# A change to a kernel

A Trainium2 kernel in raw Bass. Each change is traced through the code before it is run; then its result is given, and at the end why.

## The inputs

From the reference program:

~~~python
D_MODEL = 2048
BATCH = 1
SEQ = 256
DEPTH = 1
ATTN_WIDTH = D_MODEL // 2
CONV_WIDTH = D_MODEL - ATTN_WIDTH
D_MIX = ATTN_WIDTH + CONV_WIDTH
DIFF_HEAD_DIM = 64
N_DIFF_HEADS = ATTN_WIDTH // (2 * DIFF_HEAD_DIM)
CONV_KERNEL = 31
Q_BLOCK = 128
PEER_HEADS = 8
PEER_KEYS = 128
N_EXPERTS = PEER_KEYS * PEER_KEYS
PEER_TOPK = 16
PEER_KEY_DIM = 256
PEER_TOK_BLOCK = 64
EPS = 1e-6
IN_COLS = 3 * ATTN_WIDTH + 2 * CONV_WIDTH
kernel_name = "hybrid_diffattn_conformer_peer_block"
_drawn_inputs = setup_inputs
def setup_inputs(seed: int = 0) -> dict:
    key = jax.random.key(seed)
    ks = jax.random.split(key, 24)
    D = D_MODEL
    f32 = jnp.float32
    nrm = lambda k, shape, s: jax.random.normal(k, shape, f32) * s
    gain = lambda k, shape: 1.0 + nrm(k, shape, 0.05)
    return {
        "x": nrm(ks[0], (BATCH, SEQ, D), 1.0),
        "c": nrm(ks[1], (BATCH, D), 1.0),
        "w_ada": nrm(ks[2], (DEPTH, D, 6 * D), 0.2 * D ** -0.5),
        "b_ada": nrm(ks[3], (DEPTH, 6 * D), 0.01),
        "g_pre_mix": gain(ks[4], (DEPTH, D)),
        "g_post_mix": gain(ks[5], (DEPTH, D)),
        "g_pre_ffn": gain(ks[6], (DEPTH, D)),
        "g_post_ffn": gain(ks[7], (DEPTH, D)),
        "w_in": nrm(ks[8], (DEPTH, D, IN_COLS), D ** -0.5),
        "lambda_q1": nrm(ks[9], (DEPTH, DIFF_HEAD_DIM), 0.1),
        "lambda_k1": nrm(ks[10], (DEPTH, DIFF_HEAD_DIM), 0.1),
        "lambda_q2": nrm(ks[11], (DEPTH, DIFF_HEAD_DIM), 0.1),
        "lambda_k2": nrm(ks[12], (DEPTH, DIFF_HEAD_DIM), 0.1),
        "g_subln": gain(ks[13], (DEPTH, 2 * DIFF_HEAD_DIM)),
        "conv_w": nrm(ks[14], (DEPTH, CONV_KERNEL, CONV_WIDTH), CONV_KERNEL ** -0.5),
        "conv_b": nrm(ks[15], (DEPTH, CONV_WIDTH), 0.01),
        "conv_ln_g": gain(ks[16], (DEPTH, CONV_WIDTH)),
        "conv_ln_b": nrm(ks[17], (DEPTH, CONV_WIDTH), 0.01),
        "w_out": nrm(ks[18], (DEPTH, D_MIX, D), D_MIX ** -0.5),
        "peer_wq": nrm(ks[19], (DEPTH, D, PEER_HEADS * PEER_KEY_DIM), D ** -0.5),
        "peer_k1": nrm(ks[20], (DEPTH, PEER_KEYS, PEER_KEY_DIM // 2), (PEER_KEY_DIM // 2) ** -0.5),
        "peer_k2": nrm(ks[21], (DEPTH, PEER_KEYS, PEER_KEY_DIM // 2), (PEER_KEY_DIM // 2) ** -0.5),
        "peer_u": nrm(ks[22], (DEPTH, N_EXPERTS, D), D ** -0.5),
        "peer_v": nrm(ks[23], (DEPTH, N_EXPERTS, D), (PEER_HEADS * PEER_TOPK) ** -0.5),
    }
def setup_inputs(seed=0):
    import zlib
    import numpy as np
    out = dict(_drawn_inputs(seed))
    spreads = {}
    factors = {'g_pre_mix': 3.672,
     'g_post_mix': 4.355,
     'g_post_ffn': 8.0,
     'lambda_q1': 8.0,
     'lambda_k1': 8.0,
     'lambda_k2': 31.777,
     'g_subln': 5.113,
     'conv_b': 8.0,
     'conv_ln_g': 5.733,
     'conv_ln_b': 8.0,
     'lambda_q2': 2.778}
    for name, (base, spread) in spreads.items():
        noise = np.random.default_rng([zlib.crc32(name.encode()), seed]).standard_normal(out[name].shape)
        drawn = base * np.exp(spread * noise) if base else spread * noise
        out[name] = __import__('jax').numpy.asarray(drawn.astype(out[name].dtype))
    for name, factor in factors.items():
        out[name] = (out[name] * factor).astype(out[name].dtype)
    return out
~~~

## The kernel

This version passes the check below. Parts that the changes do not touch are left out, as marked.

~~~python
from contextlib import ExitStack
import math
import concourse.bass as bass
from concourse import mybir
P = 128
D = 2048
T = 256
KC = D // P
HEADS = 8
HEAD_DIM = 64
TAPS = 31
PAD = TAPS - 1
CONV_CHUNKS = 8
PEER_HEADS = 8
KEYS = 128
# ... lines 16 to 18 left out
SCALE = 1.0 / math.sqrt(HEAD_DIM)
# ... lines 20 to 23 left out
WIDE = 8
UNIT = 1024
UCH = UNIT // P
IN_BLOCKS = 40
BLOCKS = D // P
EXPERT_BLOCKS = KEYS
EARLY = 2 * 2 * PEER_HEADS
def at(i, step, first):
    return first if i is None else i * step + first
STEPS = {"w": 1, "p": 2, "a": 1}
class Phase:
    def __init__(self, before, n, pattern, group=None, row=0, ring=RAW):
        assert len(pattern) % ring == 0
        self.ring, self.before = ring, before
# ... lines 38 to 40 left out
        self.n, self.pattern, self.group, self.row = n, pattern, group, row
        self.u = before.u_end if before else 0
        self.first = {k: before.end[k] if before else 0 for k in "wpa"}
        self.per = len(pattern)
# ... lines 45 to 47 left out
        self.s, self.s_per, self.s_end = (x["w"] + x["p"] for x in (self.first, self.each, self.end))
        self.block = self.s // 2
# ... lines 50 to 57 left out
        ph = self.before
# ... lines 59 to 64 left out
    def done(self, j, i):
        kind = self.pattern[j]
# ... lines 67 to 69 left out
PH_SCALE = Phase(PH_SHIFT, KC // 4, "aaaaaaaa", 1, ring=WIDE)
PH_GLU = Phase(PH_SCALE, BLOCKS // 4, "ppaappaa", 2, ring=WIDE)
PH_CONV = Phase(PH_GLU, BLOCKS // 4, "ppaappaa", 2, PH_GLU.n * 2, WIDE)
PH_QKV = Phase(PH_CONV, (IN_BLOCKS - BLOCKS) // 6, 2 * "ppappapp", 3, ring=WIDE)
PH_ATT = Phase(PH_QKV, (KC - 2 * PH_QKV.n) // 2, "aaaa", 3, PH_QKV.n * 2)
PH_OUT = Phase(PH_ATT, BLOCKS // 2, "wwaawwaa", 4)
PH_WQ = Phase(PH_OUT, BLOCKS // 2, "wwww")
PH_EARLY = Phase(PH_WQ, EARLY // 2, "pppp")
PH_GATE = Phase(PH_EARLY, KC // 2, "wwawwawwawwa", 5)
PH_UP = Phase(PH_GATE, (EXPERT_BLOCKS - EARLY) // 2 - 2 * PH_GATE.n, "wwww")
PH_DOWN = Phase(PH_UP, EXPERT_BLOCKS // 2, "wwww")
# ... lines 81 to 89 left out
def build_block(nc, x, c, w_ada, b_ada, g_vecs, w_in, lambdas, g_subln, conv_w, conv_vecs,
                w_out, peer_wq, peer_keys, peer_u, peer_v, out):
    with ExitStack() as ctx:
        def sb(name, shape, dt=F32):
            return ctx.enter_context(nc.sbuf_tensor(name, shape, dt))
        def sem(name):
            return ctx.enter_context(nc.semaphore(name))
        big = sb("big", [P, KEYS * T])
        routed_v = big[:, :].rearrange("p (i t) -> p i t", t=T)
        routed_by_token = big[:, :].rearrange("p (i t) -> p t i", t=T)
# ... lines 100 to 107 left out
        xT = region(0, KC, T)
        hT = region(4096, KC, T)
        proj = region(8192, IN_BLOCKS, T)
        convT = region(8192, CONV_CHUNKS, T)
        conv_sq = region(10240, CONV_CHUNKS, T)
        mixT = region(8192, KC, T)
        squares = region(12288, KC, T)
        acc_even = region(18432, D)
        acc_odd = region(6144, D)
        head_row = region(20480, HEADS, P)
        head_col = region(21504, HEADS, HEADS)
# ... lines 119 to 125 left out
        conv_v = region(31864, 3, CONV_CHUNKS)
        lam_in = region(31888, 4, HEAD_DIM)
        stat = region(32144, 2, T)
        keysT = region(16384, 2, KEYS)
        rs = region(16640, T)
        o_sq = region(4096, HEADS, T)
        o_rs = region(31888, T)
# ... lines 133 to 158 left out
        ones = sb("ones", [P, P])
# ... lines 160 to 163 left out
        mod = sb("mod", [P, 6, KC])
# ... lines 165 to 167 left out
        sel_T = scratch[:, 0:3 * T].rearrange("p (a b) -> p a b", b=T)
        acc_last = scratch[:, 0:D]
        gel = sb("gel", [P, 2, T])
        def four_rows(v):
            return v.rearrange("p (t k) -> p t k", k=P)
        oh1 = (four_rows(raw[:, 2, 0:512]), four_rows(raw[:, 3, 0:512]), four_rows(scratch[:, 768:1280]),
# ... lines 174 to 179 stand in the diff
        sums = [tiny[:, 16:20], tiny[:, 20:24]]
        rcp = [tiny[:, 24:28], tiny[:, 28:32]]
        ps = ctx.enter_context(nc.psum_tensor("ps", [P, 8, 512], F32))
        x_saved = nc.dram_tensor("x_saved", (P, KC * T), F32, kind="Internal").ap()
        landed = [sem(f"landed{j}") for j in range(WIDE)]
        x_in, small_in = sem("x_in"), sem("small_in")
        hi_ready, lo_ready, split_used, ada_used = (sem("hi_ready"), sem("lo_ready"), sem("split_used"),
                                                    sem("ada_used"))
        lo_pool = sem("lo_pool")
        unit_done = {"w": lo_ready, "p": lo_pool, "a": ada_used}
        gemm_evac = sem("gemm_evac")
        consts, pool = sem("consts"), sem("pool")
        vec, s_first = sem("vec"), sem("s_first")
        sq_ready, ss_ready, var_ready, rs_ready = (sem("sq_ready"), sem("ss_ready"), sem("var_ready"),
                                                   sem("rs_ready"))
        silu_c, mod_sum, mod_ready = sem("silu_c"), sem("mod_sum"), sem("mod_ready")
        t_ready, h_hi, h_made, h_ready = sem("t_ready"), sem("h_hi"), sem("h_made"), sem("h_ready")
        glu_ready, tap = sem("glu_ready"), sem("tap")
        s_ready, s_read, neg_max, exp_done = sem("s_ready"), sem("s_read"), sem("neg_max"), sem("exp_done")
        a_ready, aT_ready, aT_copied = sem("a_ready"), sem("aT_ready"), sem("aT_copied")
        o_ready, o_copied, vt_ready, vt_copied = sem("o_ready"), sem("o_copied"), sem("vt_ready"), sem("vt_copied")
        lam_dots, lam_e = sem("lam_dots"), sem("lam_e")
        conv_stat = sem("conv_stat")
        conv_sq_ready, z_ready, y_ready = sem("conv_sq_ready"), sem("z_ready"), sem("y_ready")
# ... lines 204 to 209 stand in the diff
                                                                 sem("sel_ready"), sem("selT_ready"),
                                                                 sem("selT_copied"))
        oh_ready, gated_act, gated_pool, oh_used = (sem("oh_ready"), sem("gated_act"), sem("gated_pool"),
                                                    sem("oh_used"))
        w_evac, w_early, routed = sem("w_evac"), sem("w_early"), sem("routed")
        at_hi, at_lo, ff_copied, out_ready, out_done = (sem("at_hi"), sem("at_lo"), sem("ff_copied"),
                                                        sem("out_ready"), sem("out_done"))
        ada = w_ada.rearrange("(k p) n -> k p n", p=P)
        N_SMALL = 7
        block = ctx.enter_context(nc.Block())
        def low_part(engine, ph, j, i):
            s = ph.s + ph.nth(j)
            engine.wait_ge(hi_ready, at(i, ph.s_per, s + 1))
            steps = STEPS[ph.pattern[j]]
# ... lines 224 to 228 left out
        def _(sp):
            def slot_free(ph, j, i):
# ... lines 231 to 237 left out
                else:
                    before, place = ph, j - ph.ring + ph.per
                    steps = STEPS[ph.pattern[place]] * ph.each[ph.pattern[place]]
                    count = at(i, steps, ph.done(place, None) - steps)
                sp.wait_ge(unit_done[before.pattern[place]], count)
            def bring(ph, i, w, block0=0):
                for j, kind in enumerate(ph.pattern):
                    nth = ph.nth(j)
                    slot_free(ph, j, i)
                    per, src = (ph.each["a"], ada) if kind == "a" else (ph.s_per, w)
# ... lines 248 to 255 left out
                    if ph is PH_GATE and i is None and j in (2, 3):
                        sp.wait_ge(oh_used, T // 4)
                    sp.dma_start(ring[j % ph.ring], src).then_inc(landed[j % ph.ring], 16)
            for ph, w, block0 in ((PH_SHIFT, None, 0), (PH_SCALE, None, 0), (PH_GLU, w_in, 0),
                                  (PH_CONV, w_in, PH_CONV.block), (PH_QKV, w_in, BLOCKS), (PH_ATT, None, 0), (PH_OUT, w_out, 0),
                                  (PH_WQ, peer_wq, 0), (PH_EARLY, peer_u, 0), (PH_GATE, peer_u, EARLY),
                                  (PH_UP, peer_u, EARLY + 4 * PH_GATE.n), (PH_DOWN, peer_v, 0)):
                bring(ph, None, w, block0)
                with sp.Fori(1, ph.n) as i:
                    bring(ph, i, w, block0)
# ... lines 266 to 272 stand in the diff
        @block.gpsimd
        def _(gp):
            gp.memset(ones[:, :], 1.0).then_inc(consts, 1)
            gp.memset(ident[:, :], 0.0).then_inc(pool, 1)
            gp.wait_ge(pool, 1)
            gp.affine_select(out=ident[:, :], in_=ident[:, :], compare_op=ALU.not_equal, fill=1.0, base=0,
                             pattern=[[-1, P]], channel_multiplier=1).then_inc(consts, 1)
# ... lines 280 to 285 left out
            gp.wait_ge(pool, 3)
            gp.affine_select(out=distm[:, 0:128], in_=distm[:, 0:128], compare_op=ALU.is_ge, fill=FAR, base=0,
                             pattern=[[-1, 128]], channel_multiplier=1).then_inc(consts, 1)
            gp.affine_select(out=distm[:, 128:384], in_=distm[:, 128:384], compare_op=ALU.is_ge, fill=FAR,
                             base=128, pattern=[[-1, 256]], channel_multiplier=1).then_inc(consts, 1)
            gp.memset(head_row, 0.0).then_inc(pool, 1)
            gp.memset(head_col, 0.0).then_inc(pool, 1)
            gp.wait_ge(pool, 5)
            gp.affine_select(out=head_row, in_=head_row, compare_op=ALU.not_equal, fill=1.0, base=0,
                             pattern=[[-1, HEADS], [0, P]], channel_multiplier=1).then_inc(consts, 1)
# ... lines 296 to 313 stand in the diff
            act.dma_start(cT[:, :], c).then_inc(small_in, 16)
            act.dma_start(mod_b[:, :], b_ada).then_inc(small_in, 16)
            act.dma_start(gv[:, :, :], g_vecs).then_inc(small_in, 16)
            act.dma_start(gsub[:, :], g_subln).then_inc(small_in, 16)
            act.dma_start(conv_wt, conv_w).then_inc(small_in, 16)
            act.dma_start(conv_v, conv_vecs).then_inc(small_in, 16)
            act.dma_start(lam_in, lambdas.partition_broadcast(P)).then_inc(small_in, 16)
            act.wait_ge(small_in, 16 * N_SMALL)
            act.activation(cT[:, :], cT[:, :], ACT.Silu).then_inc(silu_c, 1)
            act.wait_ge(x_in, 16)
            act.activation(squares, xT, ACT.Square).then_inc(sq_ready, 1)
# ... lines 325 to 338 left out
            def hi(ph, j, i):
                s = ph.s + ph.nth(j)
                act.wait_ge(landed[j % ph.ring], ph.landed(j, i))
                if s >= 2 or i is not None:
                    act.wait_ge(split_used, at(i, ph.s_per, s - 1))
                act.activation(w_hi[:, s % 2, :], ring[j % ph.ring], ACT.Copy).then_inc(hi_ready, 1)
            def chunk(buf, b0, i, per):
                if i is None:
                    return buf[:, b0, :]
                return buf[:, bass.ds(i * per + b0, 1), :].rearrange("p o t -> p (o t)")
            def whole(b0, i, per):
                act.wait_ge(split_used, at(i, 2 * per, 2 * b0 + 2))
            def evac(buf, first_block):
                def put(b0, i, per):
                    whole(b0, i, per)
                    act.activation(chunk(buf, b0 - first_block, i, per), ps[:, b0 % 2, 0:T], ACT.Copy)\
                        .then_inc(gemm_evac, 1)
                return put
# ... lines 357 to 383 left out
            def exps(h):
                act.wait_ge(neg_max, h + 1)
                for m in range(2):
                    for qb, (a, b) in enumerate(((0, 128), (128, 384))):
                        done = act.activation(probs[:, h % 2, m, a:b], probs[:, h % 2, m, a:b], ACT.Exp,
                                              bias=mx[h % 2][:, 2 * m + qb:2 * m + qb + 1], scale=SCALE,
# ... lines 390 to 393 left out
            for h in range(HEADS):
# ... lines 395 to 397 left out
                act.activation(aT[:, h % 2, :], ps[:, 0, 0:384], ACT.Copy).then_inc(aT_copied, 1)
                act.wait_ge(o_ready, h + 1)
                act.activation(oT[:, h, :], ps[:, 1, 0:T], ACT.Copy).then_inc(o_copied, 1)
                if h + 2 < HEADS:
                    exps(h + 2)
                act.wait_ge(o_copied, h + 1)
                act.activation(o_sq[:, h, :], oT[:, h, :], ACT.Square).then_inc(o_sq_ready, 1)
# ... lines 405 to 435 stand in the diff
                    hi(PH_OUT, j, None)
            mix_out(PH_OUT.block, None, 1)
            run(PH_OUT, mix_out, start=1)
# ... lines 439 to 445 stand in the diff
            root(3)
            modulated(3, KC)
            to_q = evac(mixT, PH_WQ.block)
            run(PH_WQ, to_q, first=True)
            to_q(PH_EARLY.block - 1, None, 1)
            for n in range(8):
                act.wait_ge(sc_ready, n + 1)
                act.activation(s_all[:, 2 * n:2 * n + 2, :], ps[:, 2 + n % 2, :].rearrange("p (a b) -> p a b", a=2),
                               ACT.Copy).then_inc(sc_copied, 1)
            def gelu_stays(b0, i, per):
                whole(b0, i, per)
                act.activation(chunk(routed_v, b0 - B_UP, i, per), ps[:, b0 % 2, 0:T], ACT.Gelu)\
                    .then_inc(gemm_evac, 1)
            act.wait_ge(x2_saved, 16)
            run(PH_EARLY, gelu_stays, first=True)
            gelu_stays(PH_GATE.block - 1, None, 1)
            act.wait_ge(gate_in, 1)
# ... lines 463 to 477 stand in the diff
                    put_weights(None, j - 2)
                gated(None, j)
            with act.Fori(1, T // 16) as i:
# ... lines 481 to 485 left out
            def gelu(b0, i, per):
                whole(b0, i, per)
                rel = b0 - PH_GATE.block
                if rel >= 2 or i is not None:
                    act.wait_ge(routed, at(i, per, rel - 1))
                act.activation(gel[:, b0 % 2, :], ps[:, b0 % 2, 0:T], ACT.Gelu).then_inc(gemm_evac, 1)
            act.wait_ge(w_early, T // 4)
# ... lines 493 to 495 left out
            def down(i):
                for j in range(4):
                    if j % 2 == 0:
                        act.wait_ge(split_used, at(i, 4, PH_DOWN.s + j - 2))
                        act.activation(a_hi[:, j // 2, :], chunk(routed_v, j // 2, i, 2), ACT.Copy)\
# ... lines 501 to 513 stand in the diff
        def _(pe):
            def sum_squares(counts):
                for kc in range(KC):
                    pe.wait_ge(sq_ready, counts[kc])
                    done = pe.matmul(ps[:, 7, 0:T], ones[:, :], squares[:, kc, :], start=kc == 0, stop=kc == KC - 1)
                done.then_inc(ss_ready, 1)
            def modulation(group):
                acc = (acc_even, acc_odd, acc_even, acc_odd, acc_even, acc_last)[group]
                for dc in range(KC):
                    done = pe.matmul(ps[:, 6, group * KC + dc:group * KC + dc + 1], acc[:, dc * P:(dc + 1) * P],
                                     ones[:, 0:1], start=True, stop=True)
                done.then_inc(mod_sum, 1)
            def product(ph, n, i, chunks=None):
                b = ph.block + n
                if b >= 2 or i is not None:
                    pe.wait_ge(gemm_evac, at(i, ph.s_per // 2, b - 1))
                for half in range(2):
                    place = ph.halves(n)[half]
                    steps = STEPS[ph.pattern[place]]
                    for k in range(UCH):
                        kc = half * UCH + k
# ... lines 535 to 564 left out
            def scores(h):
# ... lines 566 to 568 left out
                for m in range(2):
                    r = slice(64 * m, 64 * m + 64)
                    bank = 2 + 2 * (h % 2) + m
# ... lines 572 to 584 left out
                done.then_inc(vt_ready, 1)
            def over_channels(src, ready):
                pe.wait_ge(*ready)
                for ch in range(CONV_CHUNKS):
# ... lines 589 to 594 stand in the diff
                if h >= 1:
                    pe.wait_ge(aT_copied, h)
                for j in range(3):
                    done = pe.transpose(ps[:, 0, j * P:(j + 1) * P], probs[:, h % 2, 0, j * P:(j + 1) * P],
# ... lines 599 to 606 left out
                pe.matmul(ps[:, 1, 128:256], v_tok[:, 2 * h, :], aT[:, h % 2, 128:256], start=True, stop=False)
                pe.matmul(ps[:, 1, 128:256], v_tok[:, 2 * h + 1, :], aT[:, h % 2, 256:384], start=False,
                          stop=True).then_inc(o_ready, 1)
                if h == 0:
# ... lines 611 to 626 stand in the diff
                                 o_rs[0:HEADS, :], start=True, stop=True)
                if h % 2:
                    done.then_inc(o_spread, 1)
            def mix_sum(b, i):
                pe.wait_ge(sq_ready, at(i, 2, b + 2))
# ... lines 632 to 663 left out
                    done = pe.transpose(ps[:, 2 + n // 2, (n % 2) * T + tt * P:(n % 2) * T + (tt + 1) * P],
                                        flat[:, tt * P:(tt + 1) * P], ident[:, :])
            done.then_inc(selT_ready, 1)
            def weights(i, j):
# ... lines 668 to 674 stand in the diff
                done.then_inc(oh_used, 1)
            pe.wait_ge(selT_copied, 1)
            for j in range(4):
                weights(None, j)
            with pe.Fori(1, T // 16) as i:
# ... lines 680 to 685 left out
            def down(i):
                for j in range(4):
                    blk = j // 2
                    if j % 2 == 0:
                        pe.wait_ge(at_lo, at(i, 2, blk + 1))
                    pe.wait_ge(lo_ready, PH_DOWN.done(j, i))
                    for k in range(UCH):
                        dt = (j % 2) * UCH + k
                        for n, (w, a) in enumerate(((w_hi, a_hi), (w_hi, a_lo), (w_lo, a_hi))):
                            done = pe.matmul(ps[:, dt // 2, (dt % 2) * T:(dt % 2 + 1) * T],
                                             w[:, j % 2, k * P:(k + 1) * P], a[:, blk, :],
                                             start=i is None and blk == 0 and n == 0 and dt % 2 == 0,
                                             stop=False, skip_group_check=True)
                    done.then_inc(split_used, 1)
            pe.wait_ge(gemm_evac, B_END)
            pe.wait_ge(mod_ready, 4)
            down(None)
            with pe.Fori(1, PH_DOWN.n) as i:
                down(i)
            pe.wait_ge(ff_copied, 8)
            sum_squares([KC + 6 + kc // 2 for kc in range(KC)])
        @block.vector
        def _(dve):
            count = [0]
            def link(ins):
                count[0] += 1
                ins.then_inc(vec, 1)
                dve.wait_ge(vec, count[0])
            def bcast_t(v, n=KC):
                return v[:, None, :].to_broadcast([P, n, T])
            def inverse_variance(bank, n, dst, done):
                link(dve.tensor_scalar(dst, bank, 1.0 / n, EPS, ALU.mult, ALU.add))
                dve.reciprocal(dst, dst).then_inc(done, 1)
            dve.wait_ge(small_in, 16 * N_SMALL)
# ... lines 720 to 727 left out
            def ada_step(ph, j, i, acc):
                nth, unit = ph.nth(j), ring[j % ph.ring]
                dve.wait_ge(landed[j % ph.ring], ph.landed(j, i))
                dst = acc[:, (nth % 2) * UNIT:(nth % 2 + 1) * UNIT]
                if i is None and ph.row == 0 and nth < 2:
                    dve.tensor_scalar(dst, unit, cT[:, 0:1], None, ALU.mult).then_inc(ada_used, 1)
                    return
                dve.wait_ge(ada_used, at(i, ph.each["a"], ph.first["a"] + nth - 1))
                kc = at(i, ph.each["a"] // 2, ph.row + nth // 2)
                dve.scalar_tensor_tensor(dst, unit, cT[:, bass.ds(kc, 1)], dst, ALU.mult, ALU.add)\
                    .then_inc(ada_used, 1)
            def sums_of(ph, acc):
                for j in range(ph.per):
                    ada_step(ph, j, None, acc)
                with dve.Fori(1, ph.n) as i:
                    for j in range(ph.per):
# ... lines 744 to 749 stand in the diff
                link(dve.tensor_tensor(mod[:, a:b, :], ps[:, 6, a * KC:b * KC].rearrange("p (a b) -> p a b", b=KC),
                                       mod_b[:, a * KC:b * KC].rearrange("p (a b) -> p a b", b=KC), ALU.add))
            def scaled(group, g):
                dve.scalar_tensor_tensor(mod[:, group, :], mod[:, group, :], 1.0, gv[:, g, :], ALU.add, ALU.mult)\
                    .then_inc(mod_ready, 1)
            def modulated(scale, n_t, n_h):
                def t(kc):
                    dve.scalar_tensor_tensor(hT[:, kc, :], xT[:, kc, :], mod[:, scale, kc:kc + 1], rs, ALU.mult,
                                             ALU.mult).then_inc(t_ready, 1)
                for kc in range(3):
                    t(kc)
                for kc in range(KC):
                    dve.wait_ge(h_made, n_t + kc + 1)
# ... lines 763 to 768 left out
            inverse_variance(ps[:, 7, 0:T], D, rs, var_ready)
            sums_of(PH_SCALE, acc_odd)
            mod_add(0, 2, mod_sum, 2)
            scaled(1, 0)
# ... lines 773 to 780 stand in the diff
                        ada_step(ph, j, i, acc)
            def glu(first, i):
                dve.wait_ge(gemm_evac, at(i, 2, 2 * first + 2))
                pair = [proj[:, bass.ds(at(i, 2, 2 * first + k), 1), :].rearrange("p o t -> p (o t)")
                        for k in range(2)]
                dst = upad[:, bass.ds(at(i, 1, first), 1), PAD:PAD + T].rearrange("p o t -> p (o t)")
                dve.tensor_tensor(dst, pair[0], pair[1], ALU.mult).then_inc(glu_ready, 1)
# ... lines 788 to 813 left out
            with dve.Fori(1, PH_CONV.n) as i:
                mixed(PH_CONV, i, acc_even)
                glu(PH_GLU.n - 1, i)
# ... lines 817 to 825 stand in the diff
                    if kind == "a":
                        ada_step(PH_QKV, j, i, acc_odd)
                    for step in steps[j * len(steps) // PH_QKV.per:(j + 1) * len(steps) // PH_QKV.per]:
# ... lines 829 to 831 left out
            dve.wait_ge(glu_ready, CONV_CHUNKS)
            with dve.Fori(1, PH_QKV.n) as i:
                qkv(i)
            def head_scores(h):
# ... lines 836 to 838 left out
                for m in range(2):
                    done = dve.scalar_tensor_tensor(probs[:, h % 2, m, :], distm, -SLOPES[h] / SCALE,
# ... lines 841 to 850 left out
            def head_combine(h):
# ... lines 852 to 858 left out
                for qb, (a, b) in enumerate(((0, 128), (128, 384))):
                    done = dve.scalar_tensor_tensor(p[:, 0, a:b], p[:, 0, a:b], r[:, qb:qb + 1], p[:, 1, a:b],
# ... lines 861 to 870 left out
            for h in range(HEADS):
                head_combine(h)
                for j in range(3 * h, min(3 * h + 3, PH_ATT.n * PH_ATT.per)):
                    ada_step(PH_ATT, j % PH_ATT.per, j // PH_ATT.per, acc_odd)
                if h + 2 < HEADS:
                    head_scores(h + 2)
                if h == 1:
# ... lines 878 to 888 stand in the diff
                dve.wait_ge(h_hi, KC + n + 1)
                dve.tensor_tensor(a_lo[:, 2 * n:2 * n + 2, :], src, a_hi[:, 2 * n:2 * n + 2, :].bitcast(F32),
# ... lines 891 to 896 stand in the diff
                dve.scalar_tensor_tensor(two, two, gsub[:, 0:1], ps[:, 2 + n, :], ALU.mult, ALU.mult)\
                    .then_inc(y_ready, 1)
# ... lines 899 to 905 stand in the diff
            scaled(4, 2)
# ... lines 907 to 924 stand in the diff
                    lo(PH_WQ, j, i)
            base = count[0]
            with dve.Fori(0, 2 * PEER_HEADS) as r:
                step = [0]
# ... lines 929 to 987 left out
            dve.tensor_copy(sel_T[:, 2, :], ps[:, 3, 0:T]).then_inc(selT_copied, 1)
            dve.wait_ge(selT_copied, 1)
            def one_hots(i, j):
                if i is not None:
                    dve.wait_ge(oh_used, at(i, 4, j - 3))
                for which, rows in enumerate((oh1, oh2)):
                    d = dve.tensor_tensor(rows[j], iota[:, None, :].to_broadcast([P, 4, P]),
# ... lines 995 to 1016 stand in the diff
                dst = routed_v[:, b, :] if i is None else \
                    routed_v[:, bass.ds(i * per + b, 1), :].rearrange("p o t -> p (o t)")
                dve.tensor_tensor(dst, dst, gel[:, b0 % 2, :], ALU.mult).then_inc(routed, 1)
            def up_body(ph, i, first=False):
                for j, kind in enumerate(ph.pattern):
# ... lines 1022 to 1034 left out
            dve.tensor_tensor(mod[:, 5, :], mod[:, 5, :], gv[:, 3, :], ALU.mult).then_inc(mod_ready, 1)
            route(B_END - 1, None, 1)
            def down(i):
                for j in range(4):
                    if j % 2 == 0:
                        src = routed_v[:, j // 2, :] if i is None else \
                            routed_v[:, bass.ds(i * 2 + j // 2, 1), :].rearrange("p o t -> p (o t)")
                        dve.wait_ge(at_hi, at(i, 2, j // 2 + 1))
# ... lines 1043 to 1067 stand in the diff
           peer_k2, peer_u, peer_v):
    import numpy as np
    import concourse.bacc as bacc
    from concourse.bass_utils import run_bass_kernel_spmd
# ... lines 1072 to 1106 left out
~~~

## The check

Each version is built for the chip and then run in the instruction-level simulator with its race detector on. The run must end, and the outputs must be finite and agree with the reference within bounds. A version can fail by a data race, a semaphore race, a deadlock, NaN or inf, wrong values, a read of memory that it has not written, or a refusal by the build. The simulator fills memory that was never written with NaN and refuses most reads of bytes that still belong to an earlier tile.

## Change 1, to the kernel above

~~~diff
--- before.py
+++ after.py
@@ -174,6 +174,7 @@
                four_rows(scratch[:, 1792:2304]))
         oh2 = (four_rows(raw[:, 2, 512:1024]), four_rows(raw[:, 3, 512:1024]), four_rows(scratch[:, 1280:1792]),
                four_rows(gel[:, :, :].rearrange("p a b -> p (a b)")))
+        early_w = sb("early_w", [P, 2, 4, EARLY])
         tiny = sb("tiny", [P, 32])
         lam_sum, lam_exp, neg_lam = tiny[:, 0:2], tiny[:, 2:4], tiny[:, 4:5]
         mx = [tiny[:, 8:12], tiny[:, 12:16]]
@@ -204,6 +205,7 @@
         o_sq_ready, o_ss, o_var = sem("o_sq_ready"), sem("o_ss"), sem("o_var")
         o_root, o_spread = sem("o_root"), sem("o_spread")
         conv_var, conv_rs, conv_n = sem("conv_var"), sem("conv_rs"), sem("conv_n")
+        x2_pool, out_pool = sem("x2_pool"), sem("out_pool")
         x2_ready, x2_saved, x2_back = sem("x2_ready"), sem("x2_saved"), sem("x2_back")
         sc_ready, sc_copied = sem("sc_ready"), sem("sc_copied")
         gate_in, gate_exp, sel_ready, selT_ready, selT_copied = (sem("gate_in"), sem("gate_exp"),
@@ -266,7 +268,10 @@
             sp.wait_ge(at_lo, EXPERT_BLOCKS)
             sp.dma_start(xT.rearrange("p a b -> p (a b)"), x_saved).then_inc(x2_back, 16)
             for q in range(4):
-                sp.wait_ge(out_ready, q + 1)
+                if q < 3:
+                    sp.wait_ge(out_ready, q + 1)
+                else:
+                    sp.wait_ge(out_pool, 1)
                 sp.dma_start(out[:, q * 1024:(q + 1) * 1024],
                              mixT[:, 4 * q:4 * q + 4, :].rearrange("p a b -> p (a b)")).then_inc(out_done, 16)
             sp.wait_ge(out_done, 64)
@@ -296,18 +301,46 @@
             gp.affine_select(out=head_col, in_=head_col, compare_op=ALU.not_equal, fill=1.0, base=0,
                              pattern=[[1, HEADS], [-1, HEADS]], channel_multiplier=0).then_inc(consts, 1)
             gp.memset(upad[:, :, 0:PAD], 0.0).then_inc(consts, 1)
-            for ph in (PH_GLU, PH_CONV, PH_QKV, PH_EARLY):
+            def low_parts(ph):
                 with gp.Fori(0, ph.n) as i:
                     for j, kind in enumerate(ph.pattern):
                         if kind == "p":
                             low_part(gp, ph, j, i)
+            def last_quarter(dst, norm, done):
+                last = slice(KC - 4, KC)
+                gp.wait_ge(rs_ready, norm)
+                gp.tensor_tensor(mixT[:, last, :], mixT[:, last, :], rs[:, None, :].to_broadcast([P, 4, T]),
+                                 ALU.mult).then_inc(pool, 1)
+                gp.wait_ge(pool, 6 if norm == 2 else 7)
+                gp.tensor_tensor(dst[:, last, :], mixT[:, last, :], xT[:, last, :], ALU.add).then_inc(done, 1)
+            for ph in (PH_GLU, PH_CONV, PH_QKV):
+                low_parts(ph)
+            gp.wait_ge(gemm_evac, PH_WQ.block)
+            last_quarter(xT, 2, x2_pool)
+            low_parts(PH_EARLY)
+            def gated(i, j):
+                gp.wait_ge(oh_ready, at(i, 4, j + 1))
+                gp.tensor_tensor(oh2[j][:, 1:4, :], oh2[j][:, 1:4, :],
+                                 sel_T[:, 2, bass.ds(at(i, 16, 4 * j + 1), 3)].unsqueeze(2)
+                                 .to_broadcast([P, 3, P]), ALU.mult).then_inc(gated_pool, 1)
+            def meet_early(i, j):
+                gp.wait_ge(w_evac, at(i, 4, j + 1))
+                dst = routed_by_token[:, bass.ds(at(i, 16, 4 * j), 4), 0:EARLY]
+                gp.tensor_tensor(dst, dst, early_w[:, j % 2], ALU.mult).then_inc(w_early, 1)
             gp.wait_ge(selT_copied, 1)
-            with gp.Fori(0, T // 16) as i:
+            for j in range(4):
+                gated(None, j)
+                if j >= 2:
+                    meet_early(None, j - 2)
+            with gp.Fori(1, T // 16) as i:
                 for j in range(4):
-                    gp.wait_ge(oh_ready, i * 4 + (j + 1))
-                    gp.tensor_tensor(oh2[j][:, 2:4, :], oh2[j][:, 2:4, :],
-                                     sel_T[:, 2, bass.ds(i * 16 + (4 * j + 2), 2)].unsqueeze(2)
-                                     .to_broadcast([P, 2, P]), ALU.mult).then_inc(gated_pool, 1)
+                    gated(i, j)
+                    meet_early(i, j - 2)
+            meet_early(None, T // 4 - 2)
+            meet_early(None, T // 4 - 1)
+            gp.wait_ge(ff_copied, 8)
+            gp.wait_ge(x2_back, 16)
+            last_quarter(mixT, 4, out_pool)
         @block.scalar
         def _(act):
             act.dma_start(xT.rearrange("p a b -> p (a b)"), x).then_inc(x_in, 16)
@@ -405,31 +438,35 @@
                 if h == 2:
                     act.wait_ge(conv_stat, 1)
                     act.activation(conv_sq, convT, ACT.Square).then_inc(conv_sq_ready, 1)
-            act.dma_start(keysT[:, 0, :], peer_keys[0]).then_inc(small_in, 16)
-            act.dma_start(keysT[:, 1, :], peer_keys[1]).then_inc(small_in, 16)
-            act.wait_ge(conv_var, 1)
-            act.activation(stat[:, 1, :], stat[:, 1, :], ACT.Sqrt).then_inc(conv_rs, 1)
-            act.wait_ge(conv_n, 1)
-            for ch in range(CONV_CHUNKS):
-                act.activation(convT[:, ch, :], convT[:, ch, :], ACT.Silu, bias=conv_v[:, 2, ch:ch + 1],
-                               scale=conv_v[:, 1, ch:ch + 1]).then_inc(z_ready, 1)
-            act.wait_ge(o_var, 1)
-            act.activation(o_rs[0:HEADS, :], o_rs[0:HEADS, :], ACT.Sqrt).then_inc(o_root, 1)
+                if h == 5:
+                    act.wait_ge(conv_var, 1)
+                    act.activation(stat[:, 1, :], stat[:, 1, :], ACT.Sqrt).then_inc(conv_rs, 1)
+                if h == 6:
+                    act.wait_ge(conv_n, 1)
+                    for ch in range(CONV_CHUNKS):
+                        act.activation(convT[:, ch, :], convT[:, ch, :], ACT.Silu, bias=conv_v[:, 2, ch:ch + 1],
+                                       scale=conv_v[:, 1, ch:ch + 1]).then_inc(z_ready, 1)
             for n in range(4):
                 act.wait_ge(z_ready, 2 * n + 2)
                 act.activation(a_hi[:, 2 * n:2 * n + 2, :], convT[:, 2 * n:2 * n + 2, :], ACT.Copy).then_inc(h_hi, 1)
+            act.wait_ge(o_var, 1)
+            act.activation(o_rs[0:HEADS, :], o_rs[0:HEADS, :], ACT.Sqrt).then_inc(o_root, 1)
+            for j in range(2):
+                hi(PH_OUT, j, None)
             for n in range(4):
                 act.wait_ge(y_ready, n + 1)
                 act.activation(a_hi[:, 8 + 2 * n:10 + 2 * n, :], oT[:, 2 * n:2 * n + 2, :], ACT.Copy)\
                     .then_inc(h_hi, 1)
-            mix_evac = evac(mixT, PH_OUT.block)
+            act.dma_start(keysT[:, 0, :], peer_keys[0]).then_inc(small_in, 16)
+            act.dma_start(keysT[:, 1, :], peer_keys[1]).then_inc(small_in, 16)
             def mix_out(b0, i, per):
-                mix_evac(b0, i, per)
-                act.wait_ge(gemm_evac, at(i, per, b0 + 1))
-                act.activation(chunk(squares, b0 - PH_OUT.block, i, per),
-                               chunk(mixT, b0 - PH_OUT.block, i, per), ACT.Square).then_inc(sq_ready, 1)
-            for j in range(2):
-                hi(PH_OUT, j, None)
+                whole(b0, i, per)
+                b = b0 - PH_OUT.block
+                gate = mod[:, 2, bass.ds(at(i, per, b), 1)]
+                act.activation(chunk(mixT, b, i, per), ps[:, b0 % 2, 0:T], ACT.Copy, scale=gate)\
+                    .then_inc(gemm_evac, 1)
+                act.activation(chunk(squares, b, i, per), ps[:, b0 % 2, 0:T], ACT.Square).then_inc(sq_ready, 1)
+            act.wait_ge(mod_ready, 2)
             act.wait_ge(h_ready, KC + 8)
             for j in range(2, PH_OUT.per):
                 if PH_OUT.pattern[j] == "w":
@@ -439,7 +476,10 @@
             mix_out(PH_WQ.block - 1, None, 1)
             root(2)
             for q in range(4):
-                act.wait_ge(x2_ready, q + 1)
+                if q < 3:
+                    act.wait_ge(x2_ready, q + 1)
+                else:
+                    act.wait_ge(x2_pool, 1)
                 act.activation(squares[:, 4 * q:4 * q + 4, :], xT[:, 4 * q:4 * q + 4, :], ACT.Square)\
                     .then_inc(sq_ready, 1)
             act.dma_start(x_saved, xT.rearrange("p a b -> p (a b)")).then_inc(x2_saved, 16)
@@ -463,15 +503,15 @@
             act.activation(gates, gates, ACT.Exp).then_inc(gate_exp, 1)
             def gated(i, j):
                 act.wait_ge(oh_ready, at(i, 4, j + 1))
-                for t in range(2):
-                    d = act.activation(oh2[j][:, t, :], oh2[j][:, t, :], ACT.Copy,
-                                       scale=sel_T[:, 2, bass.ds(at(i, 16, 4 * j + t), 1)])
-                d.then_inc(gated_act, 1)
+                act.activation(oh2[j][:, 0, :], oh2[j][:, 0, :], ACT.Copy,
+                               scale=sel_T[:, 2, bass.ds(at(i, 16, 4 * j), 1)]).then_inc(gated_act, 1)
             def put_weights(i, j):
                 act.wait_ge(oh_used, at(i, 4, j + 1))
-                act.activation(routed_by_token[:, bass.ds(at(i, 16, 4 * j), 4), EARLY:],
-                               ps[:, 2 + j % 4, :].rearrange("p (a b) -> p a b", a=4)[:, :, EARLY:], ACT.Copy)\
-                    .then_inc(w_evac, 1)
+                bank = ps[:, 2 + j % 4, :].rearrange("p (a b) -> p a b", a=4)
+                act.activation(routed_by_token[:, bass.ds(at(i, 16, 4 * j), 4), EARLY:], bank[:, :, EARLY:], ACT.Copy)
+                if i is not None or j >= 2:
+                    act.wait_ge(w_early, at(i, 4, j - 1))
+                act.activation(early_w[:, j % 2], bank[:, :, 0:EARLY], ACT.Copy).then_inc(w_evac, 1)
             act.wait_ge(selT_copied, 1)
             for j in range(4):
                 if j >= 2:
@@ -501,13 +541,13 @@
                             .then_inc(at_hi, 1)
                     hi(PH_DOWN, j, i)
             act.wait_ge(split_used, PH_DOWN.s)
+            down(None)
             act.wait_ge(routed, EXPERT_BLOCKS - EARLY)
-            down(None)
             with act.Fori(1, PH_DOWN.n) as i:
                 down(i)
             for n in range(8):
                 act.wait_ge(ff_copied, n + 1)
-                act.activation(squares[:, 2 * n:2 * n + 2, :], mixT[:, 2 * n:2 * n + 2, :], ACT.Square)\
+                act.activation(squares[:, 2 * n:2 * n + 2, :].rearrange("p a b -> p (a b)"), ps[:, n, :], ACT.Square)\
                     .then_inc(sq_ready, 1)
             root(4)
         @block.tensor
@@ -589,6 +629,10 @@
                     done = pe.matmul(ps[:, 7, 0:T], ones[:, :], src[:, ch, :], start=ch == 0,
                                      stop=ch == CONV_CHUNKS - 1)
                 done.then_inc(ss_ready, 1)
+            def head_squares(h):
+                pe.wait_ge(o_sq_ready, h + 1)
+                return pe.matmul(ps[0:HEADS, 7, 0:T], head_col[:, h, :], o_sq[:, h, :], start=h == 0,
+                                 stop=h == HEADS - 1)
             for h in range(HEADS):
                 pe.wait_ge(a_ready, h + 1)
                 pe.wait_ge(vt_copied, 4)
@@ -611,16 +655,17 @@
                     over_channels(convT, (tap, TAPS * CONV_CHUNKS))
                 if h == 3:
                     over_channels(conv_sq, (conv_sq_ready, 1))
+                if h == 5:
+                    pe.wait_ge(conv_var, 1)
+                    for g in range(4):
+                        head_squares(g)
+                if h >= 5:
+                    head_squares(h - 1)
                 if h == 6:
                     pe.wait_ge(mod_ready, 2)
                     pe.wait_ge(ada_used, PH_ATT.end["a"])
                     modulation(3)
-            pe.wait_ge(conv_var, 1)
-            for h in range(HEADS):
-                pe.wait_ge(o_sq_ready, h + 1)
-                done = pe.matmul(ps[0:HEADS, 7, 0:T], head_col[:, h, :], o_sq[:, h, :], start=h == 0,
-                                 stop=h == HEADS - 1)
-            done.then_inc(o_ss, 1)
+            head_squares(HEADS - 1).then_inc(o_ss, 1)
             pe.wait_ge(o_root, 1)
             for h in range(HEADS):
                 done = pe.matmul(ps[:, 2 + h // 2, (h % 2) * T:(h % 2 + 1) * T], head_row[0:HEADS, h, :],
@@ -668,7 +713,7 @@
                 pe.wait_ge(gated_act, at(i, 4, j + 1))
                 pe.wait_ge(gated_pool, at(i, 4, j + 1))
                 if i is not None:
-                    pe.wait_ge(w_early, at(i, 4, j - 3))
+                    pe.wait_ge(w_evac, at(i, 4, j - 3))
                 for t in range(4):
                     done = pe.matmul(ps[:, 2 + j, t * P:(t + 1) * P], oh2[j][:, t, :], oh1[j][:, t, :],
                                      start=True, stop=True)
@@ -744,6 +789,11 @@
                         ada_step(ph, j, i, acc)
             def lo(ph, j, i):
                 low_part(dve, ph, j, i)
+            def residual(dst, done):
+                for q in range(3):
+                    s = slice(4 * q, 4 * q + 4)
+                    link(dve.tensor_tensor(mixT[:, s, :], mixT[:, s, :], bcast_t(rs, 4), ALU.mult))
+                    dve.tensor_tensor(dst[:, s, :], mixT[:, s, :], xT[:, s, :], ALU.add).then_inc(done, 1)
             def mod_add(a, b, *ready):
                 if ready:
                     dve.wait_ge(*ready)
@@ -773,8 +823,8 @@
             dve.wait_ge(mod_ready, 1)
             dve.wait_ge(rs_ready, 1)
             modulated(1, 0, 0)
-            def mixed(ph, i, acc):
-                for j, kind in enumerate(ph.pattern):
+            def mixed(ph, i, acc, skip=0):
+                for j, kind in enumerate(ph.pattern[skip:], skip):
                     if kind == "w":
                         lo(ph, j, i)
                     if kind == "a":
@@ -817,9 +867,10 @@
                 for k in range(10):
                     conv_tap(0, i * 10 + (k - 9), i * 10 + (k - 9))
             def qkv(i):
-                chunks = (1,) if i is None else (i * 2, i * 2 + 1)
-                steps = [(ch, k, at(i, 2 * TAPS, k + (TAPS if i is None else n * TAPS)))
-                         for n, ch in enumerate(chunks) for k in range(TAPS)]
+                if i is None:
+                    steps = [(1, k, TAPS + k) for k in range(TAPS)]
+                else:
+                    steps = [(i * 2 + n, k, i * (2 * TAPS) + (2 * k + n - 1)) for k in range(TAPS) for n in range(2)]
                 for j, kind in enumerate(PH_QKV.pattern):
                     if kind == "w":
                         lo(PH_QKV, j, i)
@@ -878,11 +929,12 @@
                     dve.wait_ge(ss_ready, 2)
                     link(dve.tensor_scalar(stat[:, 0, :], ps[:, 7, 0:T], 1.0 / (P * CONV_CHUNKS), None, ALU.mult))
                     dve.tensor_tensor(convT, convT, bcast_t(stat[:, 0, :], 8), ALU.subtract).then_inc(conv_stat, 1)
-                if h == 5:
+                if h == 4:
                     dve.wait_ge(ss_ready, 3)
                     inverse_variance(ps[:, 7, 0:T], P * CONV_CHUNKS, stat[:, 1, :], conv_var)
-            dve.wait_ge(conv_rs, 1)
-            dve.tensor_tensor(convT, convT, bcast_t(stat[:, 1, :], 8), ALU.mult).then_inc(conv_n, 1)
+                if h == 5:
+                    dve.wait_ge(conv_rs, 1)
+                    dve.tensor_tensor(convT, convT, bcast_t(stat[:, 1, :], 8), ALU.mult).then_inc(conv_n, 1)
             dve.wait_ge(o_ss, 1)
             inverse_variance(ps[0:HEADS, 7, 0:T], P, o_rs[0:HEADS, :], o_var)
             def low_of(n, src):
@@ -891,6 +943,8 @@
                                   ALU.subtract).then_inc(h_ready, 1)
             for n in range(4):
                 low_of(n, convT[:, 2 * n:2 * n + 2, :])
+            for j in range(2):
+                lo(PH_OUT, j, None)
             for n in range(4):
                 dve.wait_ge(o_spread, n + 1)
                 two = oT[:, 2 * n:2 * n + 2, :].rearrange("p a b -> p (a b)")
@@ -899,7 +953,7 @@
             for n in range(4):
                 dve.wait_ge(y_ready, n + 1)
                 low_of(4 + n, oT[:, 2 * n:2 * n + 2, :])
-            mixed(PH_OUT, None, acc_even)
+            mixed(PH_OUT, None, acc_even, skip=2)
             with dve.Fori(1, PH_OUT.n) as i:
                 mixed(PH_OUT, i, acc_even)
             mod_add(3, 5, mod_sum, 5)
@@ -907,18 +961,14 @@
             dve.wait_ge(ss_ready, 4)
             inverse_variance(ps[:, 7, 0:T], D, rs, var_ready)
             dve.wait_ge(rs_ready, 2)
-            for q in range(4):
-                for kc in range(4 * q, 4 * q + 4):
-                    done = dve.scalar_tensor_tensor(mixT[:, kc, :], mixT[:, kc, :], mod[:, 2, kc:kc + 1], rs,
-                                                    ALU.mult, ALU.mult)
-                link(done)
-                s = slice(4 * q, 4 * q + 4)
-                dve.tensor_tensor(xT[:, s, :], xT[:, s, :], mixT[:, s, :], ALU.add).then_inc(x2_ready, 1)
+            dve.wait_ge(gemm_evac, PH_WQ.block)
+            residual(xT, x2_ready)
             dve.wait_ge(ss_ready, 5)
             inverse_variance(ps[:, 7, 0:T], D, rs, var_ready)
             dve.wait_ge(rs_ready, 3)
             dve.wait_ge(mod_ready, 3)
-            dve.wait_ge(x2_ready, 4)
+            dve.wait_ge(x2_ready, 3)
+            dve.wait_ge(x2_pool, 1)
             modulated(4, KC, KC + 8)
             with dve.Fori(0, PH_WQ.n) as i:
                 for j in range(4):
@@ -995,22 +1045,12 @@
                                           sel_T[:, which, bass.ds(at(i, 16, 4 * j), 4)].unsqueeze(2)
                                           .to_broadcast([P, 4, P]), ALU.is_equal)
                 d.then_inc(oh_ready, 1)
-            def meet_early(i, j):
-                dve.wait_ge(w_evac, at(i, 4, j + 1))
-                dst = routed_by_token[:, bass.ds(at(i, 16, 4 * j), 4), 0:EARLY]
-                dve.tensor_tensor(dst, dst, ps[:, 2 + j % 4, :].rearrange("p (a b) -> p a b", a=4)[:, :, 0:EARLY],
-                                  ALU.mult).then_inc(w_early, 1)
             dve.wait_ge(gemm_evac, PH_GATE.block)
             for j in range(4):
                 one_hots(None, j)
-                if j >= 2:
-                    meet_early(None, j - 2)
             with dve.Fori(1, T // 16) as i:
                 for j in range(4):
                     one_hots(i, j)
-                    meet_early(i, j - 2)
-            meet_early(None, T // 4 - 2)
-            meet_early(None, T // 4 - 1)
             def route(b0, i, per):
                 dve.wait_ge(gemm_evac, at(i, per, b0 + 1))
                 b = b0 - B_UP
@@ -1043,25 +1083,20 @@
                         dve.tensor_tensor(a_lo[:, j // 2, :], src, a_hi[:, j // 2, :].bitcast(F32), ALU.subtract)\
                             .then_inc(at_lo, 1)
                     lo(PH_DOWN, j, i)
-            dve.wait_ge(routed, EXPERT_BLOCKS - EARLY)
             down(None)
             with dve.Fori(1, PH_DOWN.n) as i:
                 down(i)
-            dve.wait_ge(split_used, PH_DOWN.s_end)
             for n in range(8):
-                dve.tensor_copy(mixT[:, 2 * n:2 * n + 2, :], ps[:, n, :].rearrange("p (a b) -> p a b", a=2))\
-                    .then_inc(ff_copied, 1)
+                dve.wait_ge(split_used, PH_DOWN.s_end - (n < 4))
+                for kc in (2 * n, 2 * n + 1):
+                    d = dve.tensor_scalar(mixT[:, kc, :], ps[:, n, (kc % 2) * T:(kc % 2 + 1) * T],
+                                          mod[:, 5, kc:kc + 1], None, ALU.mult)
+                d.then_inc(ff_copied, 1)
             dve.wait_ge(ss_ready, 6)
             inverse_variance(ps[:, 7, 0:T], D, rs, var_ready)
             dve.wait_ge(rs_ready, 4)
             dve.wait_ge(x2_back, 16)
-            for q in range(4):
-                for kc in range(4 * q, 4 * q + 4):
-                    d = dve.scalar_tensor_tensor(mixT[:, kc, :], mixT[:, kc, :], mod[:, 5, kc:kc + 1], rs,
-                                                 ALU.mult, ALU.mult)
-                link(d)
-                s = slice(4 * q, 4 * q + 4)
-                dve.tensor_tensor(mixT[:, s, :], mixT[:, s, :], xT[:, s, :], ALU.add).then_inc(out_ready, 1)
+            residual(mixT, out_ready)
 CHAIN_STEPS = 14
 def kernel(x, c, w_ada, b_ada, g_pre_mix, g_post_mix, g_pre_ffn, g_post_ffn, w_in, lambda_q1, lambda_k1,
            lambda_q2, lambda_k2, g_subln, conv_w, conv_b, conv_ln_g, conv_ln_b, w_out, peer_wq, peer_k1,
~~~

### Trace

1. Hunks in order.
- `early_w` [128,2,4,32] fp32, 1 KiB per partition.
- Semaphores `x2_pool`, `out_pool`.
- SP: the fourth output quarter waits on `out_pool`.
- Pool: `last_quarter`, `gated` on rows 1:4, `meet_early` from `early_w`.
- ACT: conv root and Silu moved into the head loop. `keysT` loads and `hi(PH_OUT)` moved. `mix_out` gates from PSUM and squares PSUM.
- ACT: x2 quarter 3 waits on `x2_pool`; `put_weights` copies twice; `down(None)` precedes the `routed` wait; final squares read `ps[:, n, :]`.
- PE: `head_squares` spread over heads 5 to 7; `weights` waits on `w_evac`.
- DVE: `residual` over three quarters, `mixed` with `skip`, interleaved taps, conv statistic one head earlier, `meet_early` removed, final copy scaled by `mod[:, 5]`, some waits removed.

2. Space: 1 KiB is small and the total cannot be formed from the printed lines.

3. Pool counts. Do 6 and 7 match? `gp.wait_ge(pool, 3)` is followed by two printed memsets on `pool`, giving 5. The first `last_quarter` multiply makes 6, the second 7. Operands are SBUF only (`mixT`, `rs`, `xT`), legal for Pool, which cannot reach PSUM. `rs` is not overwritten before Pool has read it: DVE's next `inverse_variance` waits on `ss_ready` 5, which needs the fourth x2 square, which needs `x2_pool` 1. `mixT` has been evacuated by then, by `gp.wait_ge(gemm_evac, PH_WQ.block)`.

4. Head statistics. PE at h=5 waits on `conv_var`, so DVE has finished reading bank 7 before `head_squares(0)` writes it. Calls: 0 to 3 and 4 at h=5, 5 at h=6, 6 at h=7, 7 afterwards; start on 0, stop on 7. ACT at h=5 waits on `conv_var`, which DVE gives at its h=4 after `ss_ready` 3, from PE's h=3. DVE at h=5 waits on `conv_rs` only after issuing `head_scores(7)`, so ACT's `exps(7)` at h=5 is not blocked. No cycle appears.

5. Taps. For i=1: the count is 61 at k=0, n=0 and 62 at n=1; k=1, n=0 waits for 63, which is 62 plus channel 2's tap 0. The last is k=30, n=1: 62+60=122, channel 3's tap 29. Each wait covers its predecessor on the same channel.

6. `mix_out` now reads the bank twice, and `gemm_evac` fires on the first read. Can PE refill the bank during the second? `product` waits `gemm_evac` for block b-2. `mix_sum` waits `sq_ready, at(i, 2, b + 2)`, that is, for the square of block b. If it is called between products n+1 and n+2 it orders the refill. The calls are in lines left out, so this stays undecided.

7. Gates. ACT scales row 0, Pool rows 1:4 with `sel_T` columns 4j+1 to 4j+3. PE waits on both. `put_weights` increments `w_evac` on its second copy, and PE's `w_evac` wait of j-3 at trip i covers bank 2+j of the previous trip (i=1, j=0: 1). `early_w[:, j % 2]` is rewritten after `w_early` j-1, which means that Pool's `meet_early(j-2)` is done. At i=1, j'=-2 (put_weights of 2): count 4+(-2)-1=1, the third wait in the sequence for index 2, needing index 0. Pool reads after `w_evac` j+1. Each slot is written before it is read.

8. `down(None)` ahead of `routed`. It reads blocks 0 and 1, which are early columns. ACT has passed `act.wait_ge(w_early, T // 4)`, so Pool's products are complete. `a_hi` is free by `split_used, PH_DOWN.s`. DVE reads the same blocks after `at_hi`, so it inherits that order. Later blocks follow ACT's `routed` wait. DVE's last `route` precedes its `down(None)`, so ACT is released.

9. Final copy. Do banks 0 to 3 finish at `s_end - 1`? Unit j=2 writes dt 0 to 7, banks 0 to 3; j=3 writes dt 8 to 15, banks 4 to 7. The condition `(n < 4)` matches. `mod[:, 5, kc:kc+1]` is a [P,1] scalar written far earlier on DVE, with a PSUM source and SBUF output, which is legal.

10. Final squares. ACT now runs, for n=0..7, `act.wait_ge(ff_copied, n + 1)` and then reads `ps[:, n, :]`. Earlier it read `mixT`, so PSUM was free after `ff_copied` 8. PE is unchanged: `pe.wait_ge(ff_copied, 8)`, then `sum_squares([KC + 6 + kc // 2 ...])`, whose matmuls write `ps[:, 7, 0:T]` with `start=kc == 0`. Which event holds PE's first write until ACT has read bank 7?

11. Count `sq_ready`: 1 for the first square of `xT`, 16 from the mix, 4 from x2, making 21 = KC+5. The value KC+6 = 22 is reached when ACT's square n=0 completes. So the kc=0 matmul needs only `ff_copied` 8 and the first square. ACT's n=7 square, which reads `ps[:, 7, :]`, would give 29. PE waits for 29 only at kc=14 (16+6+7).

12. Trace the schedule. DVE increments `ff_copied` to 8 after copying bank 7. At that moment ACT has long passed n=0, and is released by the same value 8 to read bank 7. PE is released by it too, and writes columns 0:256 of bank 7 at once. Nothing on either side orders the two. The matmuls kc=0 to 13 can all issue as their earlier squares finish, before or during the n=7 read. The same bytes are written by PE and read by ACT.

13. The Trainium skill's PSUM page says that a TensorE write and a ScalarE read of one bank and quadrant at once raise a collision, and that the hardware does not arbitrate. Even with no overlap in time the n=7 square could read partial sums instead of blocks 14 and 15. No other wait intervenes: `ff_copied` is DVE's own, and Pool's `last_quarter` comes after `rs_ready` 4.

14. Other places. `hi(PH_OUT)` on ACT follows the o_root work and `lo` on DVE follows `low_of`; `skip=2` avoids repeating the two. SP's q=3 wait uses `out_pool` 1, raised by Pool. The three `out_ready` increments match q<3. These close.

15. Weighing: the unordered pair on PSUM bank 7 at the final norm rests on printed lines and holds on every run, since both sides are released by `ff_copied` 8. The refill in step 6 would be the same class if it existed, and earlier. Wrong values could follow, but the race detector should meet the unordered accesses first. Forecast: a data race between PE's sum-of-squares matmul and ACT's square of bank 7.

Verdict before the run: it fails with a data race (chance of passing: 4 in 100).

### Result

The version failed with a data race.

~~~text
PsumBankConflict: PSUM bank conflict (core 0): PE WRITE(ps) and the earlier Activation READ(ps) both use PSUM bank 7, partitions 0-31, and nothing orders them: the earlier instruction is Activation instruction #1369 and engine PE is only synchronized with Activation instructions through #1362.
Prior Instruction I-2668 : ACT Activation wait:S[ff_copied]>=8 out=[dt.float32@big_set+15872:[[32768, 128], [1, 512]]] in=[dt.float32@ps_set+3584:[[4096, 128], [1, 512]], 0, 1, 0] func=ActivationFunctionType.Square  update:S[sq_ready]++1
Current Instruction I-5181 :  PE Matmult wait:S[sq_ready]>=22 out=[dt.float32@ps_set+3584:[[4096, 128], [1, 256]]] in=[dt.float32@big_set+12288:[[32768, 128], [1, 256]], dt.float32@ones_set:[[128, 128], [1, 128]]] start_tensor_calc=True stop_tensor_calc=False tile_size=(128, 128) tile_position=(0, 0) 
~~~

## Trying a fix

Steps 10 to 12 found this fault. Activation #1369 is the n=7 square, raising `sq_ready` to 29; PE's kc=0 matmul waits only for 22, so it knows #1362, n=0. PE's first write needs `sq_ready` at `KC + 13`.

~~~diff
--- before.py
+++ after.py
@@ -749,5 +749,5 @@
                 down(i)
             pe.wait_ge(ff_copied, 8)
-            sum_squares([KC + 6 + kc // 2 for kc in range(KC)])
+            sum_squares([KC + 13] * KC)
         @block.vector
         def _(dve):
~~~

All eight final squares now finish before PE writes bank 7, and `ff_copied` 8 still covers DVE's reads. The total is 1 + 16 + 4 + 8 = 29 = `KC + 13`, and none of those squares waits for this sum, so no cycle arises. The refill of step 6 lies earlier and raised no message. What remains is a fault in the tail, in Pool's last quarter or the output values, that this stop hid. Chance of passing: 90 in 100.

The patched version passed the check.

The run confirms that requiring `sq_ready` 29 closes the reported conflict and that nothing behind it fails the check; the patched version was not run on a chip. It cures the fault. The kept `pe.wait_ge(ff_copied, 8)` is now redundant, since ACT's last square already follows it. The patch gives up the overlap of the first fourteen matmuls with the later squares. Copying and squaring bank 7 first, with the counts adapted, might keep much of it; that was not run.

## Why change 1 failed

A wait on a semaphore protects a bank only from readers whose completion it counts, or whose completion is ordered before an increment that it counts. In the passing kernel ACT squared `mixT`, so at this point DVE was bank 7's only reader and `ff_copied` 8 covered it. Once ACT reads the bank too, that count merely releases the new reader. The rule comes from the message and from the PSUM page. A chip could raise a collision or square overwritten data (not run).

The trace in hindsight. The forecast was right, by the real cause: steps 10 to 12 decided it.

Step 7 is false in "the third wait in the sequence": for indices 0 and 1 `put_weights` skips the `w_early` wait, so index 2 makes the first one. Its count of 1 holds, though the trip loop on ACT is left out.

Step 6 rested on left-out call lines; the patched version keeps that double read and met no conflict. Step 12's "long passed n=0" is a guess about timing that the missing order does not need. Step 13 is too wide in "instead of blocks 14 and 15": PE writes only columns 0:256 of bank 7, so partial sums could stand in place of block 14 alone.

To carry over. When a reader is moved from an SBUF copy to the PSUM bank itself, check that the next writer of that bank is ordered, directly or through other waits, after the new reader's last read of it. The old copy's semaphore or the reader's first increment is not enough unless it gives that order.
